# A change to a kernel

A Trainium2 kernel in Tile. Each change is traced through the code before it is run; then its result is given, and at the end why.

## The inputs

From the reference program:

~~~python
D_MODEL = 1024
BATCH = 1
SEQ = 1024
DEPTH = 1
MIX_WIDTH = D_MODEL
ATT_WIDTH = MIX_WIDTH // 2
GMLP_WIDTH = MIX_WIDTH - ATT_WIDTH
ATT_HEAD_DIM = 64
N_ATT_HEADS = ATT_WIDTH // ATT_HEAD_DIM
N_GMLP_GROUPS = 8
GMLP_GROUP_DIM = GMLP_WIDTH // N_GMLP_GROUPS
CHUNK = 128
Q_BLOCK = 128
D_FF = 2816
CONV_WIDTH = 3
EPS = 1e-6
Q_END = ATT_WIDTH
K_END = 2 * ATT_WIDTH
V_END = 3 * ATT_WIDTH
U_END = V_END + GMLP_WIDTH
G_END = U_END + GMLP_WIDTH
IN_COLS = G_END + N_ATT_HEADS
kernel_name = "fox_gmlp_convffn_hybrid"
_drawn_inputs = setup_inputs
def setup_inputs(seed: int = 0) -> dict:
    key = jax.random.key(seed)
    ks = jax.random.split(key, 16)
    f32 = jnp.float32
    x = jax.random.normal(ks[0], (BATCH, SEQ, D_MODEL), f32)
    norm_mix_g = 1.0 + 0.02 * jax.random.normal(ks[1], (DEPTH, D_MODEL), f32)
    w_in = jax.random.normal(ks[2], (DEPTH, D_MODEL, IN_COLS), f32) * D_MODEL ** -0.5
    b_forget = 2.0 + 0.5 * jax.random.normal(ks[3], (DEPTH, N_ATT_HEADS), f32)
    gmlp_norm_g = 1.0 + 0.02 * jax.random.normal(ks[4], (DEPTH, GMLP_WIDTH), f32)
    w_spatial = jax.random.normal(ks[5], (DEPTH, N_GMLP_GROUPS, CHUNK, CHUNK), f32) * CHUNK ** -0.5
    b_spatial = 1.0 + 0.1 * jax.random.normal(ks[6], (DEPTH, N_GMLP_GROUPS, CHUNK), f32)
    w_out = jax.random.normal(ks[7], (DEPTH, MIX_WIDTH, D_MODEL), f32) * MIX_WIDTH ** -0.5
    norm_ffn_g = 1.0 + 0.02 * jax.random.normal(ks[8], (DEPTH, D_MODEL), f32)
    w_up = jax.random.normal(ks[9], (DEPTH, D_MODEL, 2 * D_FF), f32) * D_MODEL ** -0.5
    conv_w = jax.random.normal(ks[10], (DEPTH, CONV_WIDTH, 2 * D_FF), f32) * CONV_WIDTH ** -0.5
    conv_b = 0.01 * jax.random.normal(ks[11], (DEPTH, 2 * D_FF), f32)
    w_down = jax.random.normal(ks[12], (DEPTH, D_FF, D_MODEL), f32) * D_FF ** -0.5
    norm_final_g = 1.0 + 0.02 * jax.random.normal(ks[13], (D_MODEL,), f32)
    return {"x": x, "norm_mix_g": norm_mix_g, "w_in": w_in, "b_forget": b_forget,
            "gmlp_norm_g": gmlp_norm_g, "w_spatial": w_spatial, "b_spatial": b_spatial,
            "w_out": w_out, "norm_ffn_g": norm_ffn_g, "w_up": w_up, "conv_w": conv_w,
            "conv_b": conv_b, "w_down": w_down, "norm_final_g": norm_final_g}
def setup_inputs(seed=0):
    import zlib
    import numpy as np
    out = dict(_drawn_inputs(seed))
    spreads = {}
    factors = {'norm_mix_g': 3.543,
     'gmlp_norm_g': 8.0,
     'norm_ffn_g': 4.552,
     'conv_b': 22.153,
     'norm_final_g': 7.537}
    for name, (base, spread) in spreads.items():
        noise = np.random.default_rng([zlib.crc32(name.encode()), seed]).standard_normal(out[name].shape)
        drawn = base * np.exp(spread * noise) if base else spread * noise
        out[name] = __import__('jax').numpy.asarray(drawn.astype(out[name].dtype))
    for name, factor in factors.items():
        out[name] = (out[name] * factor).astype(out[name].dtype)
    return out
~~~

## The kernel

This version passes the check below. Parts that the changes do not touch are left out, as marked.

~~~python
from contextlib import ExitStack
import concourse.bass as bass
import concourse.tile as tile
from concourse import mybir
from concourse.masks import make_identity
from concourse._compat import with_exitstack
F32 = mybir.dt.float32
F32R = mybir.dt.float32r
BF16 = mybir.dt.bfloat16
AF = mybir.ActivationFunctionType
ALU = mybir.AluOpType
AX = mybir.AxisListType
P = 128
# ... lines 14 to 24 left out
class Pace:
    def __init__(self, tc):
        self.tc, self.slot, self.ring, self.made, self.stacks, self.gone = tc, {}, {}, [], {}, {}
        self.place, self.held = None, {}
    def pool(self, p, side="left", ring=1):
        pace = self
        stack = self.stacks.setdefault(side, [])
        class Paced:
            under = stack[-1] if stack else None
            sizes, after = {}, ()
            def tile(self, shape, dt, tag=None, bufs=None, name=None, **kw):
                key = name
                if tag is not None:
                    bufs, n = bufs or ring, pace.ring.get((id(p), tag), 0)
                    pace.ring[id(p), tag] = n + 1
                    key = "%s.%d" % (tag, n % bufs) if bufs > 1 else tag
                    kw.update(tag=key, bufs=1)
                t = p.tile(shape, dt, name=name, **kw)
                size = 2 if dt == BF16 else 4
                for n in shape[1:]:
                    size *= n
                self.sizes[key] = max(self.sizes.get(key, 0), (size + 31) // 32 * 32)
                full = t.tensor.name if hasattr(t, "tensor") else t.name
                pace.slot[full] = self, key
                pace.made.append(full)
                return t
            def extent(self, key=None):
# ... lines 52 to 55 left out
                if side == "right":
                    top = self.under.extent()[0] if self.under else 1 << 20
                    low = top - sum(self.sizes.values())
                if key is None:
                    return low, low + sum(self.sizes.values())
# ... lines 61 to 64 left out
            def release(self):
                assert stack.pop() is self
                pace.gone.setdefault(side, []).append(self)
# ... lines 68 to 70 left out
        q.after = tuple(self.gone.get(side, ()))
        stack.append(q)
        return q
    def prior(self, uses):
        now, prev = {"sb": [], "psum": []}, {}
        for name in self.made:
            pool, key = self.slot[name]
            a, b = pool.extent(key)
            old, keep = set(), []
            for x, y, n in now[pool.space]:
# ... lines 81 to 84 left out
                else:
                    keep.append((x, y, n))
            now[pool.space] = keep + [(a, b, name)]
            prev[name] = set().union(*({n} if n in uses else prev[n] for n in old))
# ... lines 89 to 91 left out
    def note(self):
        self.place = len(self.tc.nc.cur_bb.bb.instructions)
    def hold(self):
        self.held[len(self.tc.nc.cur_bb.bb.instructions)] = self.place
    def plain(self):
        self.mark = len(self.tc.nc.cur_bb.bb.instructions)
    def view(self, a):
# ... lines 99 to 103 left out
        if t.name in self.slot:
            if self.slot[t.name][0].space == "psum":
# ... lines 106 to 124 left out
    def cost(self, i, eng):
# ... lines 126 to 132 left out
        sb = lambda a: a.bass_ap.tensor.name in self.slot and not self.psum(a)
# ... lines 134 to 141 left out
        if eng == "PE":
# ... lines 143 to 147 left out
        ptr = sum(1 for a in ins if size(a) == 1 and n > 1)
        if eng == "DVE":
# ... lines 150 to 158 left out
            if "TensorTensor" not in kind and len(full) < 2 and not ptr:
                d = n / (1.92 if all(sb(a) for a in ins + outs) else .96) + 150
            else:
                d = n / .96 + 146 + (60 if ptr else 0)
            quick = "TensorTensor" not in kind and len(full) < 2 and not ptr and n > 64 and all(sb(a) for a in ins + outs)
            return d - 80, d, 1 if quick or sum(1 for a in full if size(a) > 8 and sb(a)) >= 2 else 0
        if eng == "ACT":
            d = n / 1.2 + (160 if any(self.psum(a) for a in ins) else 195) + 100 * ptr
# ... lines 167 to 170 left out
    def bank(self, name):
        return name in self.slot and self.slot[name][0].space == "psum"
    def psum(self, a):
        s = self.slot.get(a.bass_ap.tensor.name)
        return s is not None and s[0].space == "psum"
    def settle(self, rounds=3):
        names = {mybir.EngineType.PE: "PE", mybir.EngineType.DVE: "DVE", mybir.EngineType.Activation: "ACT",
                 mybir.EngineType.Pool: "POOL", mybir.EngineType.SP: "SP"}
        ops, seen, uses, opens = [], {}, {}, {}
        tail, behind, order_deps, index = set(), {}, [], {}
        for j, i in list(enumerate(self.tc.nc.cur_bb.bb.instructions))[self.first:]:
            eng = names.get(i.engine)
            rd = [v for v in map(self.view, i.ins) if v]
            wr = [v for v in map(self.view, i.outs) if v]
            if eng is None or not wr:
                continue
            k = len(ops)
            index[j] = k
            if j in self.held:
                assert ops[index[self.held[j]]][1] == eng
                order_deps.append((k, index[self.held[j]]))
            if j >= self.mark:
                tail.add(k)
                if eng in behind:
                    order_deps.append((k, behind[eng]))
                behind[eng] = k
            if eng == "PE" and not i.start_tensor_calc:
                rd = rd + wr
            deps = set()
            for w, vs in ((False, rd), (True, wr)):
                for name, a, b, m, tile_ in vs:
                    old, keep, hits = seen.setdefault(name, []), [], 0
                    for o in old:
                        hit = o[2] < b and a < o[3] and o[4] & m
                        if hit and (w or o[1] or self.bank(name) and ops[o[0]][1] != eng):
                            deps.add(o[0])
                            hits += 1
                        if not (w and hit and a <= o[2] and o[3] <= b and not o[4] & ~m and tile_):
                            keep.append(o)
                    keep.append((k, w, a, b, m))
                    seen[name] = keep
                    if tile_:
                        uses.setdefault(name, set()).add(k)
                        if not hits:
                            opens.setdefault(name, set()).add(k)
            deps.discard(k)
            c = self.cost(i, eng)
            ops.append((i, eng, c, deps, SET.get(str(getattr(i, "func", "")).split(".")[-1], 0) if eng == "ACT" else 0))
        for x, y in order_deps:
            ops[x][3].add(y)
        prev = self.prior(uses)
        for name, ks in opens.items():
            for old in prev[name]:
                for k in ks:
                    ops[k][3].update(uses[old] - {k})
        whose = {}
        for name, ks in uses.items():
            whose.setdefault(self.slot[name][0], set()).update(ks)
        for p in {p: 0 for p, _ in self.slot.values()}:
            if p.after:
                ops.append((None, "TURN", (0, 0, 0), set().union(*(whose[q] for q in p.after)), 0))
                for k in whose[p]:
                    ops[k][3].add(len(ops) - 1)
        n = len(ops)
        succ = [[] for _ in range(n)]
        for k, o in enumerate(ops):
            for d in o[3]:
                succ[d].append(k)
        line, count = [k for k in range(n) if not ops[k][3]], [len(o[3]) for o in ops]
        for k in line:
            for q in succ[k]:
                count[q] -= 1
                if not count[q]:
                    line.append(q)
        assert len(line) == n, [(ops[k][0].name, str(ops[k][0])) for k in range(n) if count[k]][:4]
        at, t = [0.0] * n, 0.0
        for k, o in enumerate(ops):
            at[k] = t
            if o[1] == "PE":
                t += o[2][0]
        best = None
        for _ in range(rounds):
            due = [0.0] * n
            for k in reversed(line):
                o = ops[k]
# ... lines 256 to 259 left out
                for s in succ[k]:
                    d = min(d, due[s] - (o[2][0] if ops[s][1] == o[1] != "SP" else o[2][1] + HOP))
                due[k] = d
            order, start, end = self.run(ops, succ, due)
# ... lines 264 to 266 left out
        for eng, seq in best[1].items():
            for x, y in zip(seq, seq[1:]):
                self.tc.add_manual_dep(ops[y][0], ops[x][0].name, mybir.DependencyInfo(
                    mybir.DependencyClass.NoSync, mybir.DependencyReason.DATA), reason="order")
        return best[0]
    def run(self, ops, succ, due):
        n = len(ops)
        left = [len(o[3]) for o in ops]
        ready = [0.0] * n
        can = {e: [] for e in ("PE", "DVE", "ACT", "POOL", "SP", "TURN")}
# ... lines 277 to 282 left out
        for k in range(n):
            if not left[k]:
                can[ops[k][1]].append(k)
        while done < n:
            pick = None
            for e, ks in can.items():
# ... lines 289 to 292 left out
                if e == "PE":
                    sign = -NARROW if brief else NARROW
                    k = min((k for k in ks if ready[k] <= soon + LOOK[e]),
                            key=lambda k: (due[k] + (sign if ops[k][2][2] < 60 else 0.0), k))
                    s = max(f, ready[k], head + ops[k][2][2])
# ... lines 298 to 303 left out
            i, e, (cad, lat, x), deps, fn = ops[k]
            turn = e == "TURN"
# ... lines 306 to 324 left out
            if not turn:
                order[e].append(k)
            done += 1
            for q in succ[k]:
                r = s if turn or ops[q][1] == "TURN" else s + cad if ops[q][1] == e and not dma else fin + HOP
# ... lines 330 to 332 left out
                if not left[q]:
                    can[ops[q][1]].append(q)
        return order, start, end
SLACK, BACKLOG, NARROW = 30000.0, 3000.0, 600.0
LOOK = {"PE": 0.0, "DVE": 0.0, "ACT": 0.0, "POOL": 0.0, "SP": 0.0, "TURN": 0.0}
@with_exitstack
def block_kernel(ctx: ExitStack, tc: tile.TileContext, xT, xtok, wuv, wuw, wv, wqk, wf, cpk, xg, bfv,
# ... lines 340 to 342 left out
    pace = Pace(tc)
    cst = pace.pool(ctx.enter_context(tc.tile_pool(name="cst", bufs=1)))
    sml = pace.pool(ctx.enter_context(tc.tile_pool(name="sml", bufs=1)), ring=4)
    early = pace.pool(tc.alloc_tile_pool(name="early", bufs=1))
    raws = pace.pool(tc.alloc_tile_pool(name="raws", bufs=1, side="right"), "right")
    late = pace.pool(tc.alloc_tile_pool(name="late", bufs=1, side="right"), "right")
    drm = ctx.enter_context(tc.tile_pool(name="drm", bufs=1, space=bass.MemoryType.DRAM))
    psa = pace.pool(ctx.enter_context(tc.tile_pool(name="psa", bufs=1, space=bass.MemoryType.PSUM)), "psum")
    pace.start()
# ... lines 352 to 357 left out
    def nm(s):
        uid[0] += 1
        return f"{s}_{uid[0]}"
    BUFS = {"x1": 2, "x2": 2, "t3": 1, "t2": 1, "t01": 1, "V": 4, "H0": 1, "H1": 1, "H2": 1, "H3": 1, "G0": 1, "G1": 1, "G2": 1, "G3": 1, "wy": 2, "gg": 2,
# ... lines 362 to 388 left out
    for _ in range(WARM):
# ... lines 390 to 392 left out
    ident = cst.tile([P, P], F32, name="ident")
    make_identity(nc, ident)
# ... lines 395 to 399 left out
    pool.affine_select(out=b3, in_=b3, pattern=[[-8, 8], [0, 8]], compare_op=ALU.is_ge,
                       fill=0.0, base=0, channel_multiplier=1)
    fz = cst.tile([64, P], F32, name="fz")
    ng1 = cst.tile([P, 8], F32, name="ng1")
    rstd1 = cst.tile([P, 8], F32, name="rstd1")
    ss1 = cst.tile([P, 8], F32, name="ss1")
    bcol = cst.tile([64, 2], F32, name="bcol")
    qd = drm.tile([8, 2, 64, 1024], F32, name="qd")
    kd = drm.tile([8, 2, 64, 1024], F32, name="kd")
    rbd = drm.tile([8, P], F32, name="rbd")
    ncd = drm.tile([8, 1024], F32, name="ncd")
    zd = drm.tile([8, 1024], F32, name="zd")
    vd = drm.tile([2, P, 2, 512], F32, name="vd")
    hpd = drm.tile([8, P, 1024], F32, name="hpd")
    h2d = drm.tile([8, P, 1024], F32, name="h2d")
    hx = drm.tile([NFF // 2, 7, P, 512], F32, name="hx")
    rsd = drm.tile([8, 8, P], F32, name="rsd")
    def split_w(src, hl, hi_eng="act", lo_eng="dve"):
        h, l = hl
        if hi_eng == "act":
            act.copy(h, src)
        elif hi_eng == "pool":
            pool.tensor_copy(h, src)
        else:
            dve.tensor_copy(h, src)
        eng = dve if lo_eng == "dve" else pool
        return eng.tensor_tensor(out=l, in0=src, in1=f32(h), op=ALU.subtract)
    def xset(tags):
        return [sb(t, [P, 2, 2, 512], F32R) for t in tags]
    RAW = {n: [sb(t, [P, 2, 520 if n == "x11" else 512]) for t in tags] for n, tags in (
        ("x21", ("V", "V")), ("x11", ("H", "H")), ("x22", ("x1", "x2")), ("x12", ("t3", "t2")))}
    XS = {n: xset(tags) for n, tags in (("B11", ("V", "V")), ("T2", ("H", "H")), ("B21", ("x1", "x2")))}
    def xs(n, hl, k):
# ... lines 433 to 441 left out
    def load_x(n, k, row, hf):
        sp.dma_start(out=xr(n, k), in_=xT[hf, row])
    lo, hi = slice(0, 512), slice(512, 1024)
# ... lines 445 to 451 left out
    def own(n, src, k, row, cuts=(0, 512), g=None):
        g = gk(row) if g is None else g
        for a, b in zip(cuts, cuts[1:]):
            act.activation(xs(n, 0, k)[:, a:b], src[:, a:b], AF.Copy, scale=g)
            dve.scalar_tensor_tensor(out=xs(n, 1, k)[:, a:b], in0=src[:, a:b], scalar=g,
                                     in1=f32(xs(n, 0, k))[:, a:b], op0=ALU.mult, op1=ALU.subtract)
    def hl_of(n, j, src):
        act.copy(x2(n, 0, j), src)
        dve.tensor_tensor(out=x2(n, 1, j), in0=src, in1=f32(x2(n, 0, j)), op=ALU.subtract)
    tj = sb("G", [P, 2, 2, 512])
    tmp = [[sb("pt", [P, 2, 512]) for _ in range(3)], [sb("t01", [P, 2, 512]), tj[:, 0], tj[:, 1]]]
    ua = [sb("raw", [P, 2, 512]) for _ in range(4)]
# ... lines 464 to 475 left out
    wl = [sb("A", [P, 2, 2, 512]) for _ in range(2)]
# ... lines 477 to 482 left out
    for p_ in range(2):
        t = sb("G", [P, 2, 2, 512])
        for j in range(2):
            sp.dma_start(out=t[:, j], in_=wuw[2 * p_ + j])
            gb.append(t[:, j])
    vgt = [sb("G", [P, 4, 512]) for _ in range(2)]
    ut = [sb("A", [P, 4, 512]) for _ in range(2)]
    def tsplit(src, neg=False, hi_eng="act"):
        w = ring()
        if neg:
            act.activation(w[:, 0], src, AF.Copy, scale=-1.0)
            dve.scalar_tensor_tensor(out=w[:, 1], in0=src, scalar=-1.0, in1=f32(w[:, 0]),
                                     op0=ALU.mult, op1=ALU.subtract)
# ... lines 496 to 498 left out
    def tmul(banks, w, n, k, first, apart=False):
        ops = [(m, c) for m in range(4) for c in range(3)]
        for m, c in sorted(ops, key=lambda o: (o[1] > 0, o)) if apart else ops:
            ms = slice(m * P, (m + 1) * P)
# ... lines 503 to 510 left out
    B = [bank() for _ in range(4)]
    S = [sbank() for _ in range(4)]
    for k in range(4):
        w = tsplit(ua[k][:, 0, :], hi_eng="act" if k else "dve")
        if k == 0:
# ... lines 516 to 518 left out
            dve.tensor_scalar(out=ng1, in0=g1, scalar1=-1.0, scalar2=None, op0=ALU.mult)
# ... lines 520 to 525 left out
    for m in range(4):
        act.copy(vgt[0][:, m, :], B[m])
# ... lines 528 to 532 left out
    def t2_of(j):
        t1, t2, t3 = tmp[j]
        for c in range(2):
            k = 2 * j + c
            act.activation(t3[:, c], xr("x22", k), AF.Copy, scale=gk(4 + k))
            dve.scalar_tensor_tensor(out=t2[:, c], in0=t1[:, c], scalar=gk(k), in1=t3[:, c],
                                     op0=ALU.mult, op1=ALU.add)
# ... lines 540 to 542 left out
    hl_of("T2", 0, tmp[0][1])
    t2_of(1)
    values_low(2)
    hl_of("T2", 1, tmp[1][1])
# ... lines 547 to 550 left out
    def sum23(k):
        a11, a21, a22 = ua[k][:, 0, :], gb[k][:, 0, :], gb[k][:, 1, :]
        s2.append(sb("gg", [P, 512]))
# ... lines 554 to 565 left out
    for m in range(4):
        act.copy(ut[1][:, m, :], B[m])
# ... lines 568 to 574 left out
    for j in range(2):
        t1, t2, t3 = tmp[j]
        for c in range(2):
            k = 2 * j + c
            dve.scalar_tensor_tensor(out=t3[:, c], in0=xr("x12", k), scalar=gk(k, True), in1=t3[:, c],
                                     op0=ALU.mult, op1=ALU.add)
    XS["B22"] = xset(("t3", "t2"))
    for k in range(4):
        own("B22", xr("x22", k), k, 4 + k)
    XS["T3"] = xset(("x1", "x2"))
    for j in range(2):
        hl_of("T3", j, tmp[j][2])
    tprod(S, lambda k: ua[k][:, 0, :], "T3", True)
# ... lines 588 to 600 left out
    for j in range(2):
        t2 = tmp[j][1]
        for c in range(2):
            k = 2 * j + c
            dve.scalar_tensor_tensor(out=t2[:, c], in0=xr("x21", k), scalar=gk(4 + k, True), in1=t2[:, c],
                                     op0=ALU.mult, op1=ALU.add)
    XS["T4"] = xset(("V", "V"))
    for j in range(2):
        hl_of("T4", j, tmp[j][1])
# ... lines 610 to 621 left out
    def scale_row():
        pst = sbank()
        pe.transpose(pst[0:8, 0:P], rstd1, ident)
# ... lines 625 to 628 left out
    def product(ps, w, n, first):
        c = 0
        for k in range(4):
            ks = slice(k * P, (k + 1) * P)
# ... lines 633 to 662 left out
    def q1(i, tag):
# ... lines 664 to 666 left out
        act.copy(xu[i][:, 0, :], qa)
# ... lines 668 to 675 left out
    def forget():
# ... lines 677 to 680 left out
        dve.tensor_scalar(out=bcol[:, 1:2], in0=bcol[:, 0:1], scalar1=-1.0, scalar2=None, op0=ALU.mult)
        dve.tensor_tensor(out=wfa[:, 8:12, :], in0=wfa[:, 0:4, :], in1=wfa[:, 4:8, :], op=ALU.add)
        dve.tensor_scalar(out=wfa[:, 12:16, :], in0=wfa[:, 0:4, :], scalar1=-1.0, scalar2=None, op0=ALU.mult)
# ... lines 684 to 690 left out
        for hf in range(2):
            ps = sbank()
            ops = ([("B11", k, k) for k in range(4)] + [("B21", k, 4 + k) for k in range(4)] if hf == 0 else
                   [("B22", k, 8 + k) for k in range(4)] + [("T3", k, 12 + k) for k in range(4)])
            for i, (n, k, wi) in enumerate(ops):
# ... lines 696 to 699 left out
            act.copy(zh, ps[32:40, :])
            dve.tensor_tensor(out=zh, in0=ps[0:8, :], in1=zh, op=ALU.add)
            dve.tensor_tensor(out=zh, in0=zh, in1=rb[0:8, hf * 512:hf * 512 + 512], op=ALU.mult)
        sp.dma_start(out=zd, in_=zr)
    def forget_sums():
# ... lines 705 to 707 left out
        dve.scalar_tensor_tensor(out=z, in0=m, scalar=2.0, in1=z, op0=ALU.mult, op1=ALU.subtract)
# ... lines 709 to 723 left out
    def gate_work():
        for hf in (1, 0):
# ... lines 726 to 735 left out
            if not gg:
                gg.append(sb("gg", [P, 512]))
                sp.dma_start(out=gg[0], in_=ggain.to_broadcast((P, 512)))
            for t in range(4):
                v = vgt[hf][:, t, :]
                v3 = v.rearrange("p (g d) -> p g d", d=64)
                rt = r[:, t * 8:t * 8 + 8]
                dve.tensor_tensor(out=v3, in0=v3, in1=rt.unsqueeze(2).to_broadcast((P, 8, 64)), op=ALU.mult)
                yield
                dve.tensor_tensor(out=v, in0=v, in1=gg[0], op=ALU.mult)
                yield
    gw = gate_work()
    def gate(n):
        for _ in range(n):
            next(gw, None)
    for _ in gw:
# ... lines 752 to 754 left out
    def emit(t, dst, i, scale, parts):
        for o in parts:
            dve.scalar_tensor_tensor(out=t[:, 1, o], in0=t[:, 1, o], scalar=scale, in1=rb[:, o],
                                     op0=ALU.mult, op1=ALU.mult)
            act.copy(t[:, 0, o].bitcast(F32R), t[:, 1, o])
# ... lines 760 to 763 left out
    def vg_split(c):
        vgs.append(sb("H", [P, 2, 2, 8, 64], F32R))
        for hf in (1, 0):
# ... lines 767 to 769 left out
            act.copy(h, src)
            dve.tensor_tensor(out=l, in0=src, in1=f32(h), op=ALU.subtract)
    def head_loads(h):
        ab, nb = sb("x1", [P, 2, 1024], F32R), sb("x2", [P, 2, 1024], F32R)
# ... lines 774 to 781 left out
    def wv_load():
        t = sb("raw", [P, 2, 512])
        sp.dma_start(out=t, in_=wv[len(wvr)])
        wvr.append(t)
    def nxt_of(i):
# ... lines 787 to 792 left out
        W.append(w)
# ... lines 794 to 801 left out
    def qk_step(i, qa, nxt):
        w, t = W[i], xu[i]
        x1, u2 = t[:, 0, :], t[:, 1, :]
# ... lines 805 to 807 left out
        dve.tensor_tensor(out=u2, in0=qb, in1=x1, op=ALU.subtract)
        qc = psq("c")
        product(qc, w.w["S3"], "T3", True)
        dve.tensor_tensor(out=tk[:, 1, hi], in0=u2, in1=qc, op=ALU.subtract)
        w.split("S1")
        if i > 0:
            product(qa, w.w["A12"], "B21", False)
            act.copy(tq[:, 1, lo], qa)
        else:
            dve.tensor_tensor(out=tq[:, 1, lo], in0=q2, in1=x1, op=ALU.add)
# ... lines 818 to 829 left out
        dve.tensor_tensor(out=tk[:, 1, lo], in0=u2, in1=qc, op=ALU.subtract)
# ... lines 831 to 843 left out
        dve.tensor_tensor(out=tq[:, 1, hi], in0=qd_, in1=u2, op=ALU.subtract)
# ... lines 845 to 852 left out
    for _ in gw:
# ... lines 854 to 857 left out
    def evac_v(tt, ps):
        if tt % 2 == 0:
            V.append(sb("V", [P, 2, 8, 2, 64], F32R))
# ... lines 861 to 863 left out
        dve.scalar_tensor_tensor(out=v[:, tt % 2, :, 1, :], in0=p3, scalar=rstd1[:, tt:tt + 1],
                                 in1=f32(v[:, tt % 2, :, 0, :]), op0=ALU.mult, op1=ALU.subtract)
# ... lines 866 to 869 left out
    ws = [sb("wy", [P, 8, P], F32R) for _ in range(2)]
# ... lines 871 to 879 left out
    def spatial_out(g):
        ps = sps[g]
        for hf in range(2):
            u3 = ut[hf][:, :, g * 64:(g + 1) * 64]
            dve.scalar_tensor_tensor(out=u3, in0=ps[:, hf * 256:(hf + 1) * 256].rearrange("p (t d) -> p t d", d=64),
                                     scalar=bs[:, g:g + 1], in1=u3, op0=ALU.add, op1=ALU.mult)
# ... lines 886 to 888 left out
    def turn_a(c, hf):
# ... lines 890 to 892 left out
        for t in range(4):
            pe.transpose(ps[:, t * P:(t + 1) * P], ut[hf][:, t, c * P:(c + 1) * P], ident)
        tps[c, hf] = ps
        act.copy(sgT[c][:, 0, hf * 512:hf * 512 + 512], ps)
    def turn_b(c, hf):
        o, ps = slice(hf * 512, hf * 512 + 512), tps[c, hf]
        dve.tensor_tensor(out=sgT[c][:, 1, o], in0=ps, in1=f32(sgT[c][:, 0, o]), op=ALU.subtract)
    vds = []
    for p_ in range(2):
        vds.append(sb("pt", [P, 2, 512]))
        sp.dma_start(out=vds[p_], in_=vd[p_])
    SP_ = [4 + (pn["s"] + m) % 4 for m in range(4)]
    S = [sbank() for _ in range(4)]
    def lbank():
        return ring_bank("lg", (0, 1, 2))
    def tbank():
        return ring_bank("tr", (3, SP_[2]))
# ... lines 910 to 918 left out
    class Head:
        def __init__(self, h):
            self.h, self.p, self.hh = h, h // 2, h % 2
            self.A, self.B, self.ck, self.B2 = loaded.pop(h, None) or head_loads(h)
            self.rs = sml.tile([P, 8], F32, tag="rs", name=nm("rs"))
            self.pair, self.t, self.lg, self.pt, self.po, self.mn = {}, {}, {}, {}, {}, {}
        def select(self, j):
            w1, w2 = (j - j % 2 + 1) * P, (j - j % 2 + 2) * P
            if j % 2 == 0:
                self.pair[j // 2] = sb(TTAG[j // 2][self.hh], [P, 512 if j == 0 else w1 + w2])
            pair = self.pair[j // 2]
            t = self.t[j] = pair[:, 0:w1] if j % 2 == 0 else pair[:, w1:w1 + w2]
# ... lines 931 to 933 left out
        def logits(self, j, c):
            n = (j + 1) * P
            e = min(n, c + 512)
            qs = slice(j * P, (j + 1) * P)
# ... lines 938 to 948 left out
        def expo(self, j):
            act.activation(self.t[j], self.t[j], AF.Exp, bias=self.mn[j], scale=-1.0, accum_out=self.rs[:, j:j + 1])
        def turn(self, hf, k):
            o = max(0, k - 4 * hf) * P
            ps = tbank()
            for q in range(max(k, 4 * hf), 4 * hf + 4):
                pe.transpose(ps[:, (q - 4 * hf) * P:(q - 4 * hf + 1) * P], self.t[q][:, k * P:(k + 1) * P], ident)
            self.pt[hf, k] = (ps, o)
        def cast(self, hf, k):
            ps, o = self.pt[hf, k]
            pt = sb("pt", [P, 2, 512], F32R)
            act.copy(pt[:, 0, o:512], ps[:, o:512])
# ... lines 961 to 964 left out
        def weigh(self, hf, k):
            _, o, pt = self.pt[hf, k]
# ... lines 967 to 969 left out
            po = self.po[hf]
            for s, n in ((0, P), (1, 64)):
                for c in (0, 256) if s and not o else (o,):
                    e = 256 if s and not o and not c else 512
                    pe.matmul(po[0:n, c:e], lhs[:, 0:n], pt[:, s, c:e], start=(k == 0 and s == 0),
                              stop=(k == 4 * hf + 3 and s == 1), skip_group_check=True)
        def leave_a(self, hf):
            o, r = slice(hf * 512, hf * 512 + 512), slice(self.hh * 64, self.hh * 64 + 64)
            act.copy(attF[self.p][r, 0, o], self.po[hf][64:128, :])
        def leave_d(self, hf):
            o, r = slice(hf * 512, hf * 512 + 512), slice(self.hh * 64, self.hh * 64 + 64)
            pace.note()
            dve.tensor_tensor(out=attF[self.p][r, 0, o], in0=self.po[hf][0:64, :], in1=attF[self.p][r, 0, o], op=ALU.add)
        def sums_a(self):
            dve.reciprocal(self.rs, self.rs)
        def sums_b(self):
            self.ptr = tbank()
            pe.transpose(self.ptr[0:8, 0:P], self.rs, ident)
        def sums_c(self):
            rt = self.pair[0][0:8, 384:512]
            act.copy(rt, self.ptr[0:8, 0:P])
            act.dma_start(out=rsd[self.h], in_=rt)
            sp.dma_start(out=attF[self.p][self.hh * 64:self.hh * 64 + 64, 1, :],
                         in_=rsd[self.h].rearrange("a b -> (a b)").unsqueeze(0).to_broadcast((64, 1024)))
    def pair_end(p, eng):
        attT[p] = sb(("A", "A", "G0", "G2")[p], [P, 2, 1024], F32R)
        f = attF[p]
        for o in (slice(0, 512), slice(512, 1024)):
            if eng is dve:
                pace.hold()
            eng.tensor_tensor(out=f[:, 0, o], in0=f[:, 0, o], in1=f[:, 1, o], op=ALU.mult)
            yield
            (pool.tensor_copy if eng is pool else act.copy)(attT[p][:, 0, o], f[:, 0, o])
            yield
            eng.tensor_tensor(out=attT[p][:, 1, o], in0=f[:, 0, o], in1=f32(attT[p][:, 0, o]), op=ALU.subtract)
            yield
    class Gated:
        def __init__(self):
            self.q, self.done, self.w, self.hs = [(hf, tt) for hf in range(2) for tt in range(8)], [], {}, {}
            self.ops, self.raw = [], {}
            self.place = sb("t01", [P, 2, 512])
        def load_w(self, hf, kp):
            self.raw[hf, kp] = sb("raw", [P, 2, 512])
            sp.dma_start(out=self.raw[hf, kp], in_=wos[hf, kp])
        def split(self, hf, k):
            w = sb("whl", [P, 2, 512], F32R)
            split_w(self.raw[hf, k // 2][:, k % 2, :], (w[:, 0], w[:, 1]), "act", "pool")
# ... lines 1017 to 1021 left out
        def some(self, n):
            for m in range(n):
                if not self.ops:
# ... lines 1025 to 1028 left out
                    self.ops = [(u, k, i) for k in range(4) for i in range(3)]
                (u, k, i) = self.ops.pop(0)
# ... lines 1031 to 1035 left out
                ts_ = slice(tt * P, (tt + 1) * P)
# ... lines 1037 to 1040 left out
                if not self.ops:
                    self.done.append((u, self.bank))
# ... lines 1043 to 1050 left out
    def wo_load():
        for k in range(4):
            wraw.append(sb("raw", [P, 1024]))
            sp.dma_start(out=wraw[k], in_=woa[k])
    def wo_split(k, hf, lo_eng):
        if hf == 0:
            if k < 2:
                wo.append([sb("whl", [P, 2, 512], F32R) for _ in range(2)])
            else:
                t = sb(("G1", "G3")[k - 2], [P, 2, 1024], F32R)
                wo.append([t[:, :, j * 512:j * 512 + 512] for j in range(2)])
# ... lines 1062 to 1064 left out
    heads = [Head(0)]
# ... lines 1066 to 1069 left out
    for h, j, c in stream:
        if (h, j) not in picks:
            picks.append((h, j))
    def w1(k):
        return tsplit(wvr[k][:, 1, :])
    def tm(i):
        if i < 4:
            tmul(S, w0[i], "T3", i, True)
# ... lines 1078 to 1080 left out
    def piece():
# ... lines 1082 to 1084 left out
        if (j, c) == (0, 0) and 0 < h < 7:
            heads.append(Head(h + 1))
        while nsel[0] < len(picks) and nsel[0] <= picks.index((h, j)) + 1 and picks[nsel[0]][0] < len(heads):
            heads[picks[nsel[0]][0]].select(picks[nsel[0]][1])
            nsel[0] += 1
        heads[h].logits(j, c)
        lates.append((h, j, c))
    def finish_piece():
        for h, j, c in lates:
            if heads[h].least(j, c):
                exps.append((h, j))
        lates.clear()
    def run_exps():
        for h, j in exps:
            heads[h].expo(j)
# ... lines 1100 to 1102 left out
    for i in range(8):
# ... lines 1104 to 1108 left out
        if 1 <= i <= 4:
            spatial_out(2 * i - 2)
            spatial_out(2 * i - 1)
            w1s.append(w1(i - 1))
# ... lines 1113 to 1115 left out
        if i == 4:
# ... lines 1117 to 1119 left out
            heads.append(Head(1))
        for _ in range((0, 0, 1, 1, 1, 2, 2, 2)[i]):
# ... lines 1122 to 1131 left out
    for _ in range(1):
# ... lines 1133 to 1137 left out
    for s in range(STEPS + BEHIND + 1):
        h, g = divmod(s, 12)
        if g == 0 and h % 2 == 0 and h < 8:
            attF[h // 2] = sb(("t2", "t3")[h // 2 % 2], [P, 2, 1024])
        b = s - BEHIND
        bh, bg = divmod(b, 12)
        hf, k = GROUPS[bg]
        ends = 0 <= b < STEPS and k == 4 * hf + 3
        gated.leave()
        if ends:
            heads[bh].weigh(hf, k)
            heads[bh].leave_a(hf)
            heads[bh].leave_d(hf)
        if s < STEPS:
            heads[h].turn(*GROUPS[g])
            heads[h].cast(*GROUPS[g])
        run_exps()
        if s < STEPS:
            heads[h].lows(*GROUPS[g])
        piece()
        finish_piece()
        if g == 2 and h < 8:
            heads[h].sums_a()
        for m in {0: (0, 1, 2), 1: (3,)}.get(s, ()):
            evac_v(4 + m, S[m])
        acc += FILL_RATE
        acc -= gated.some(int(acc))
        if 0 <= b < STEPS and not ends:
            heads[bh].weigh(hf, k)
        if g == 3 and h < 8:
            heads[h].sums_b()
            heads[h].sums_c()
        if s == 20:
            gated.load_w(1, 0)
            gated.load_w(1, 1)
        if s in (27, 51, 85):
            pe_gen = pair_end((27, 51, 85).index(s), pool)
        if s in range(27, 33) or s in range(51, 57) or s in range(85, 91):
            next(pe_gen)
        if s == 54:
            wo_load()
        if 91 <= s < 95:
            wo_split((s - 91) // 2, (s - 91) % 2, "dve")
        if 95 <= s < 97:
            wo_split(2, s - 95, "pool")
        if s == 97:
            end = pair_end(3, dve)
        if s in (97, 98):
            next(end)
    for _ in end:
        pass
    for hf in range(2):
# ... lines 1190 to 1192 left out
    upl = pace.pool(tc.alloc_tile_pool(name="upl", bufs=1, reuse_waits="tile"))
    xtp = pace.pool(tc.alloc_tile_pool(name="xtp", bufs=1, reuse_waits="tile"))
    g2b = xtp.tile([P, 1024], F32, name="g2b")
    sp.dma_start(out=g2b, in_=g2r.to_broadcast((P, 1024)))
    XB = {}
    def xb_tile(pool_, n):
        XB[n] = pool_.tile([P, 2, 4, 512], F32R, tag="x" + n, bufs=1, name="x" + n)
    for n in ("B11", "B21", "T2", "T3"):
        xb_tile(upl, n)
    def ut_(pool_, tag, shape, dt, bufs):
        return pool_.tile(shape, dt, tag=tag, bufs=bufs, name=nm(tag))
    xt = {n: xtp.tile([P, 4, 512], F32, tag="xt" + n, name="xt" + n) for n in ("B11", "B21", "B22")}
    AHEAD = 2
    def upw_a(i):
# ... lines 1207 to 1209 left out
        def split(names):
            for n in names:
                t = ut_(upl, "wha", [P, 2, 512], F32R, 4)
# ... lines 1213 to 1216 left out
    def upw_b(i, out, inplace=False):
# ... lines 1218 to 1221 left out
        if inplace:
            s = [a21, ut_(upl, "sg", [P, 512], F32, 4), a11, a12]
# ... lines 1224 to 1226 left out
        else:
            s = [ut_(upl, "sg", [P, 512], F32, 4) for _ in range(4)]
# ... lines 1229 to 1233 left out
        def split(names):
            for n in names:
                t = ut_(upr, "whb", [P, 2, 512], F32R, 6)
# ... lines 1237 to 1242 left out
    def wmm(tt, hf, ps, ks_):
        ts_ = slice(tt * P, (tt + 1) * P)
# ... lines 1245 to 1252 left out
    def hadd(tt, hf, ps):
        o = slice(hf * 512, hf * 512 + 512)
        dve.tensor_tensor(out=h2[tt][:, o], in0=ps, in1=h2[tt][:, o], op=ALU.add)
    def norm2(tt):
        xn[tt] = ut_(xtp, "xn", [P, 1024], F32, 2)
# ... lines 1258 to 1261 left out
        dve.scalar_tensor_tensor(out=xn[tt], in0=h2[tt], scalar=r, in1=g2b, op0=ALU.mult, op1=ALU.mult)
        sp.dma_start(out=h2d[tt], in_=h2[tt])
    def lo_of(n, c, src):
        dve.tensor_tensor(out=XB[n][:, 1, :, c], in0=src, in1=f32(XB[n][:, 0, :, c]), op=ALU.subtract)
    def hl_of(n, c, src):
        act.copy(XB[n][:, 0, :, c], src)
        lo_of(n, c, src)
    def flip(tt):
        c = slice((tt % 4) * P, (tt % 4) * P + P)
        pp = []
        for kh in range(2):
            ps = sbank()
            for j in range(4):
                k = 4 * kh + j
                pe.transpose(ps[:, j * P:(j + 1) * P], xn[tt][:, k * P:(k + 1) * P], ident)
            pp.append(ps.rearrange("p (k t) -> p k t", k=4))
        if tt < 4:
            for n, p3 in (("B11", pp[0]), ("B21", pp[1])):
                act.copy(XB[n][:, 0, :, c], p3)
                act.copy(xt[n][:, :, c], p3)
            for n, p3 in (("B11", pp[0]), ("B21", pp[1])):
                lo_of(n, c, p3)
            return
        b11, b21, b22 = (xt[n][:, :, c] for n in ("B11", "B21", "B22"))
        t3 = ut_(xtp, "t3", [P, 4, P], F32, 1)
        t2 = ut_(xtp, "t2", [P, 4, P], F32, 1)
        act.copy(b22, pp[1])
        dve.tensor_tensor(out=b11, in0=b11, in1=pp[0], op=ALU.subtract)
        dve.tensor_tensor(out=t3, in0=b22, in1=pp[0], op=ALU.subtract)
        dve.tensor_tensor(out=t2, in0=b22, in1=b11, op=ALU.add)
        hl_of("T2", c, t2)
        hl_of("T3", c, t3)
        dve.tensor_tensor(out=b21, in0=t2, in1=b21, op=ALU.subtract)
    WA = [upw_a(i) for i in range(AHEAD)]
    W = [WA[0][1](("A11", "A12"))]
    first = (0, 4, 1, 5)
    banks8 = {(tt, hf): (bank() if hf == 0 else sbank()) for tt in first for hf in range(2)}
    for tt in first:
        for hf in range(2):
            wmm(tt, hf, banks8[tt, hf], (0, 1, 2))
    W.append(WA[1][1](("A11", "A12")))
    WB = [upw_b(0, W[0], True), upw_b(1, W[1], True)]
    prev = None
    for tt in (0, 4, 1, 5, 2, 3, 6, 7):
        hload(tt)
        for hf in range(2):
            if tt in first:
                wmm(tt, hf, banks8[tt, hf], (3,))
                hadd(tt, hf, banks8[tt, hf])
# ... lines 1311 to 1319 left out
    upr = pace.pool(tc.alloc_tile_pool(name="upr", bufs=1, side="right", reuse_waits="tile"), "right")
    for n in ("T1", "T4", "B22"):
        xb_tile(upr, n)
    def product(ps, w, xb, first, last):
        n = 0
        for k in range(4):
            ks = slice(k * P, (k + 1) * P)
            for wi, xi in ((0, 0), (0, 1), (1, 0)):
                pe.matmul(ps, w[:, wi, ks], xb[:, xi, k, :], start=(first and n == 0), stop=(n == 11),
                          skip_group_check=True)
                n += 1
    def psq(tag):
        return bank() if tag in "ab" else sbank()
    ahead = []
    for i in range(AHEAD):
        for j in range(2):
            q = psq("a")
            product(q, W[i]["A11" if j == 0 else "A12"], XB["B11" if j == 0 else "B21"], True, True)
            ahead.append(q)
        if i == 0:
            flip(7)
            WB[0](("S2", "S3"))
    def late_sum(n, src):
        for j in range(2):
            k = slice(2 * j, 2 * j + 2)
            act.copy(XB[n][:, 0, k, :], xt[src][:, k, :])
            dve.tensor_tensor(out=XB[n][:, 1, k, :], in0=xt[src][:, k, :], in1=f32(XB[n][:, 0, k, :]), op=ALU.subtract)
    late_sum("T1", "B11")
    WB[0](("S1",))
    late_sum("T4", "B21")
    late_sum("B22", "B22")
    HID = [None] * NFF
    def up_a(i, w):
        qa = psq("a")
        x1 = ut_(pst_[0], "u", [P, 512], F32, 5)
        ha = ut_(pst_[0], "h", [P, 1024], F32, 3)
        product(qa, w["A11"], XB["B11"], True, True)
        act.copy(x1, qa)
        return qa, x1, ha
    def up_a2(i, w, st):
        qa, x1, ha = st
        product(qa, w["A12"], XB["B21"], False, True)
        act.copy(ha[:, 0:512], qa)
    def conv(h, c, ch):
        w = [cp[:, C_CW + ch * 3 + t:C_CW + ch * 3 + t + 1] for t in range(3)]
        act.activation(c, h, AF.Identity, bias=cp[:, C_CB + ch:C_CB + ch + 1], scale=w[2])
        dve.scalar_tensor_tensor(out=c[:, 1:1024], in0=h[:, 0:1023], scalar=w[1], in1=c[:, 1:1024],
                                 op0=ALU.mult, op1=ALU.add)
        dve.scalar_tensor_tensor(out=c[:, 2:1024], in0=h[:, 0:1022], scalar=w[0], in1=c[:, 2:1024],
                                 op0=ALU.mult, op1=ALU.add)
    def up_b(i, w, st, early_a2, nxt):
        qa, x1, ha = st
        pp = pst_[0]
        qb = psq("c" if i == 0 else "b")
        product(qb, w["S2"], XB["T2"], True, True)
        next(nxt)
        u2 = ut_(pp, "u", [P, 512], F32, 5)
        dve.tensor_tensor(out=u2, in0=qb, in1=x1, op=ALU.subtract)
        qc = psq("c")
        product(qc, w["S3"], XB["T3"], True, True)
        u3 = ut_(pp, "u", [P, 512], F32, 5)
        dve.tensor_tensor(out=u3, in0=u2, in1=qc, op=ALU.subtract)
        if not early_a2:
            up_a2(i, w, st)
        qd_ = psq("d")
        product(qd_, w["S1"], XB["T1"], True, True)
        hg = ut_(pp, "h", [P, 1024], F32, 3)
        dve.tensor_tensor(out=hg[:, 512:1024], in0=u3, in1=qd_, op=ALU.subtract)
        product(qc, w["A22"], XB["T4"], False, True)
        dve.tensor_tensor(out=hg[:, 0:512], in0=u2, in1=qc, op=ALU.subtract)
        ahead_ = i in (1, 2)
        if ahead_:
            product(qd_, w["S4"], XB["B22"], False, True)
        st = next(nxt)
        cg = ut_(pp, "cg", [P, 1024], F32, 1)
        conv(hg, cg, NFF + i)
        next(nxt)
        act.activation(cg, cg, AF.Silu)
        if not ahead_:
            product(qd_, w["S4"], XB["B22"], False, True)
        dve.tensor_tensor(out=ha[:, 512:1024], in0=qd_, in1=u2, op=ALU.subtract)
        ca = ut_(pp, "ca", [P, 1024], F32, 3)
        conv(ha, ca, i)
        dve.tensor_tensor(out=ca, in0=ca, in1=cg, op=ALU.mult)
# ... lines 1404 to 1407 left out
            sp.dma_start(out=hx[p_, 0], in_=ca[:, 0:512])
        else:
            sp.dma_start(out=hx[p_, 1], in_=ca[:, 0:512])
            sp.dma_start(out=hx[p_, 2], in_=ca[:, 512:1024])
            e, o = HID[i - 1], ca
            s = [ut_(pp, "hs", [P, 512], F32, 3) for _ in range(4)]
            dve.tensor_tensor(out=s[0], in0=e[:, 512:1024], in1=o[:, 512:1024], op=ALU.add)
            dve.tensor_tensor(out=s[1], in0=s[0], in1=e[:, 0:512], op=ALU.add)
            dve.tensor_tensor(out=s[2], in0=e[:, 0:512], in1=e[:, 512:1024], op=ALU.add)
            dve.tensor_tensor(out=s[3], in0=s[1], in1=o[:, 0:512], op=ALU.add)
            for j in range(4):
                sp.dma_start(out=hx[p_, 3 + j], in_=s[j])
        return st
    xtp.release()
    pst_ = [pace.pool(tc.alloc_tile_pool(name="pst", bufs=1, reuse_waits="tile"))]
    def waited(i):
        x1 = ut_(pst_[0], "u", [P, 512], F32, 5)
        ha = ut_(pst_[0], "h", [P, 1024], F32, 3)
        act.copy(x1, ahead[2 * i])
        dve.tensor_tensor(out=ha[:, 0:512], in0=ahead[2 * i + 1], in1=x1, op=ALU.add)
        return None, x1, ha
    st = waited(0)
    WB[0](("A22", "S4"))
    def nxt_of(i):
        if i + 1 == NFF:
            while True:
                yield None
        if i + 1 < AHEAD:
            w, wb = W[i + 1], WB[i + 1]
            wa = lambda names: None
        else:
            w, wa = upw_a(i + 1)
            wb = upw_b(i + 1, w)
            W.append(w)
# ... lines 1442 to 1452 left out
    pst_[0].release()
    dn = pace.pool(tc.alloc_tile_pool(name="dn", bufs=1, reuse_waits="tile"))
# ... lines 1455 to 1458 left out
    RING = {"xr": (upl, "sg", 4), "xh": (upl, "wha", 4), "wh": (upr, "whb", 6)}
    def dt_(tag, shape, dt):
        p_, t, n = RING[tag]
        return ut_(p_, t, shape, dt, n)
    wd, big = [], []
    for p_, n in ((upl, "B11"), (upl, "T2"), (upl, "B21"), (upl, "T3"), (upr, "T1"), (upr, "T4"), (upr, "B22")):
        t = ut_(p_, "x" + n, [P, 2, 4, 512], F32, 1)
        for j in range(2):
            (wd if len(wd) < NP else big).append(t[:, j])
# ... lines 1468 to 1471 left out
    def dprod(xn_, wsrc, bk, first, wb=None, tail=1):
# ... lines 1473 to 1483 left out
        def step(m, p_, xh, wh, cs=slice(0, 512), at=None):
            ms = slice(m * P, (m + 1) * P)
            for n, (xi, wi) in enumerate(((0, 0), (0, 1), (1, 0))):
# ... lines 1487 to 1509 left out
    def t3(p_):
# ... lines 1511 to 1517 left out
    lo, hi = slice(0, 512), slice(512, 1024)
    def first_half(tt, j):
        dve.tensor_scalar(out=ssb[:, tt:tt + 1], in0=ssf[:, tt, j:j + 1], scalar1=1.0 / 1024, scalar2=EPS,
                          op0=ALU.mult, op1=ALU.add)
    dprod("A11", blk(0), 0, True, 0)
    x1, x3, u2 = ([t[:, m, :] for m in range(4)] for t in big)
    for m in range(4):
        act.copy(x1[m], banks[m])
# ... lines 1526 to 1530 left out
    for m in range(4):
        act.copy(x3[m], banks[4 + m])
    dprod("A12", blk(2), 0, False, 2)
    for m in range(4):
        dve.tensor_tensor(out=y[m][:, lo], in0=banks[m], in1=y[m][:, lo], op=ALU.add)
        act.activation(u2[m], y[m][:, lo], AF.Square, accum_out=ssf[:, m, 0:1])
# ... lines 1537 to 1545 left out
    def finish(tt, done):
# ... lines 1547 to 1551 left out
        for c in range(0, 512, n):
            d, t = slice(done.start + c, done.start + c + n), slice(todo.start + c, todo.start + c + n)
            act.activation(y[tt][:, d], y[tt][:, d], AF.Copy, scale=r)
            dve.scalar_tensor_tensor(out=y[tt][:, t], in0=y[tt][:, t], scalar=r, in1=gfb[:, t],
                                     op0=ALU.mult, op1=ALU.mult)
        sp.dma_start(out=out[tt * P:(tt + 1) * P, :], in_=y[tt])
    def gain(tt, half):
        dve.tensor_tensor(out=y[tt][:, half], in0=y[tt][:, half], in1=gfb[:, half], op=ALU.mult)
    for m in range(4):
        dve.tensor_tensor(out=u2[m], in0=banks[m], in1=x1[m], op=ALU.subtract)
        dve.tensor_tensor(out=y[m][:, hi], in0=y[m][:, hi], in1=u2[m], op=ALU.subtract)
        act.activation(x1[m], y[m][:, hi], AF.Square, accum_out=ssf[:, m, 1:2])
        gain(m, lo)
        finish(m, lo)
        dve.tensor_tensor(out=y[4 + m][:, lo], in0=y[4 + m][:, lo], in1=u2[m], op=ALU.add)
    dprod("S3", t3, 4, True)
    for m in range(4):
        dve.tensor_tensor(out=u2[m], in0=u2[m], in1=banks[4 + m], op=ALU.subtract)
        dve.tensor_tensor(out=y[4 + m][:, hi], in0=y[4 + m][:, hi], in1=u2[m], op=ALU.add)
# ... lines 1571 to 1574 left out
    pace.plain()
    qs = [slice(c, c + 256) for c in range(0, 1024, 256)]
    rows = [slice(tt * P, (tt + 1) * P) for tt in range(8)]
# ... lines 1578 to 1586 left out
    def scaled(tt, cs):
        dve.scalar_tensor_tensor(out=y[tt][:, cs], in0=y[tt][:, cs], scalar=ssf[:, tt, 0:1], in1=gfb[:, cs],
                                 op0=ALU.mult, op1=ALU.mult)
    def rest(tt, cs):
        act.activation(y[tt][:, cs], y[tt][:, cs], AF.Copy, scale=ssf[:, tt, 0:1])
    def store(eng, tt, cs):
        eng.dma_start(out=out[rows[tt], cs], in_=y[tt][:, cs])
    for tt in (4, 5):
# ... lines 1595 to 1601 left out
        store(sp, tt, slice(0, 1024))
# ... lines 1603 to 1612 left out
    dve.scalar_tensor_tensor(out=ssb[:, 7:8], in0=ssf[:, 7, 1:2], scalar=1.0 / 1024, in1=ssb[:, 7:8],
                             op0=ALU.mult, op1=ALU.add)
# ... lines 1615 to 1617 left out
    dve.scalar_tensor_tensor(out=x3[3][:, qs[1]], in0=y[7][:, qs[1]], scalar=1.0, in1=y[7][:, qs[1]],
                             op0=ALU.mult, op1=ALU.mult, accum_out=ssf[:, 7, 0:1])
# ... lines 1620 to 1628 left out
    pace.settle()
    dn.release()
    upl.release()
# ... lines 1632 to 1670 left out
~~~

## The check

Each version is built for the chip and then run in the instruction-level simulator with its race detector on. The run must end, and the outputs must be finite and agree with the reference within bounds. A version can fail by a data race, a semaphore race, a deadlock, NaN or inf, wrong values, a read of memory that it has not written, or a refusal by the build. The simulator fills memory that was never written with NaN and refuses most reads of bytes that still belong to an earlier tile. Tile gives a tile its slot at its first write; tiles of one tag take their slots in the order in which the code first writes them, while other ready work may be reordered; a deadlock over slots is found when the kernel is built.

## Change 1, to the kernel above

~~~diff
--- before.py
+++ after.py
@@ -226,11 +226,6 @@
         whose = {}
         for name, ks in uses.items():
             whose.setdefault(self.slot[name][0], set()).update(ks)
-        for p in {p: 0 for p, _ in self.slot.values()}:
-            if p.after:
-                ops.append((None, "TURN", (0, 0, 0), set().union(*(whose[q] for q in p.after)), 0))
-                for k in whose[p]:
-                    ops[k][3].add(len(ops) - 1)
         n = len(ops)
         succ = [[] for _ in range(n)]
         for k, o in enumerate(ops):
~~~

### Trace

1. There is one hunk, in `Pace.settle`. It deletes the loop that, for each pool with a non-empty `p.after`, appended a pseudo-op `(None, "TURN", (0, 0, 0), ...)`. That op depended on every instruction of the pools in `after`, and every instruction of pool `p` depended on it. No tile, tag, shape, bank or instruction operand changes. Only the per-engine order emitted by `add_manual_dep` can change.

2. Leftover names. `whose` is still built and is no longer read, which is harmless. `can` in `run` still has the key `"TURN"`, now an empty list. `LOOK["TURN"]` and `turn = e == "TURN"` remain valid. The handling of an empty list lies in the omitted lines 289 to 292. Most other lists also become empty during a run, so an empty one is an ordinary case. No crash is visible here.

3. Pools affected. `q.after = tuple(self.gone.get(side, ()))` is filled only by earlier releases on the same side. `cst`, `sml`, `early`, `raws` and `late` are created before any release. `upl` and `xtp` come after the head loop, `upr` follows on the right, and `pst` and `dn` come later. `xtp.release()` precedes `pst_`, and `pst_[0].release()` precedes `dn`. So `pst` certainly had a TURN over `xtp`, and `dn` one over `xtp` and `pst`. The releases of `early` and `late` are in omitted lines, but `upl` and `upr` follow in their place.

4. Do byte overlaps lose their order? `prior` walks all tiles by address: `a, b = pool.extent(key)` compared with the ranges in `now`. `settle` then adds `ops[k][3].update(uses[old] - {k})` for each opening write. An instruction that opens `pst`'s `u` still follows all uses of the `xtp` tiles beneath it. Data dependencies on shared bytes stay in the graph, and Tile adds its own semaphores. A race or a stale read does not follow from the deletion.

5. What did TURN add beyond step 4? In `run`, the ready time is `r = s if turn or ops[q][1] == "TURN" else s + cad ... else fin + HOP`. A TURN becomes ready at its predecessors' start times, not at their ends, and it passes its own time on unchanged. It therefore said nothing about data completion. It said that every instruction of the released pool must be issued, in schedule order, before any instruction of the new pool. That is the shape of an allocation rule: a new pool takes over the stack region once the old pool's users have been placed.

6. Does the resulting order now change? Take `sp.dma_start(out=g2b, ...)`. It reads only an input and writes a new `xtp` tile, so its only dependencies are the users of the bytes beneath it. A released `early` tile whose last use falls well before the last head leaves such a DMA ready while `pair_end(3, dve)` and the final heads still run. `run` selects by readiness and due time, so an otherwise idle SP can take it early. The same applies at `xtp` to `pst`: `waited(0)` writes `u` once its bank and the bytes below are free, while other `xtp` readers such as `late_sum` may be unplaced.

7. Is an early pick fatal? `settle` fixes each engine's sequence as a chain: `for x, y in zip(seq, seq[1:])` with `add_manual_dep(... NoSync ...)`. Suppose engine E has new-pool instruction N before old-pool instruction O. N needs its slot, which by step 5's rule needs O placed; O needs N placed by the chain. That is a cycle, and a deadlock over slots is found when the kernel is built.

8. Could `reuse_waits="tile"` dissolve the cycle? The pools carry it, and the address bookkeeping of `prior` fits waiting per tile. If allocation followed overlapping tiles only, step 4's edges would suffice and the order would be legal. The printed code does not say what that argument does. Against this stands the start-time rule of step 5, which would be pointless if completion edges per tile covered everything. The point stays open, leaning towards the cycle.

9. The local graph check. `assert len(line) == n` tests only the modelled graph. Removing nodes and edges cannot create a cycle there, so it will not report the problem; the cycle would appear in Tile's own scheduling.

10. Weighing. Values, space and operand legality are untouched, and data order is retained by step 4. The exposed fault is an issue order that crosses a pool boundary, turned into a hard chain by step 7. The forecast is a deadlock found at build. The remaining chance of a pass rests on per-tile reuse together with the `prior` edges.

Verdict before the run: it deadlocks (chance of passing: 24 in 100).

### Result

The version deadlocked.

~~~text
DeadlockException: Deadlock detected!
  line 1662, in kernel: with tile.TileContext(nc) as tc:
~~~

## Why change 1 failed

Another version passed the same check. Against the failing version (the hunks that bear on the fault; 7 others are left out):

~~~diff
--- before.py
+++ after.py
@@ -226,6 +226,11 @@
         whose = {}
         for name, ks in uses.items():
             whose.setdefault(self.slot[name][0], set()).update(ks)
+        for p in {p: 0 for p, _ in self.slot.values()}:
+            if p.after:
+                ops.append((None, "TURN", (0, 0, 0), set().union(*(whose[q] for q in p.after)), 0))
+                for k in whose[p]:
+                    ops[k][3].add(len(ops) - 1)
         n = len(ops)
         succ = [[] for _ in range(n)]
         for k, o in enumerate(ops):
~~~

The deleted loop in `settle` made every instruction of a pool `p` follow every instruction of the released pools in `p.after`. Without it, `run` is held across a pool change only by the data edges and by the edges `prior` derives from overlapping bytes. An instruction of a later pool whose own bytes are free can then be placed ahead of instructions of a released pool on the same engine.

`settle` fixes that sequence: `for x, y in zip(seq, seq[1:])` feeds `add_manual_dep` with a NoSync edge. If Tile makes the new pool's first write wait for releases that need the old pool's later instructions, and the chain puts one of those behind that write, neither can be issued. The message, `Deadlock detected!` at `with tile.TileContext(nc) as tc:`, fits a stop during scheduling but names no pool, tile or engine pair, so which pair is unknown; `xtp` to `pst` or `dn` is likely among the candidates.

The hunk shown of the repair puts the loop back, so the fixed order again respects pool turnover. That cures the order rather than hiding a report. The deciding rule comes from the code (TURN edges plus the chain) and the message; the exact wait behind `reuse_waits="tile"` is inferred.

On a chip. The build stops while the instructions are being ordered, so no program exists and nothing reaches a chip.

The trace in hindsight. Steps 5 to 7 decided it: TURN ordered issue across pools, and the chain hardened an order that lacked it. Step 5 holds for the printed code: the counts in `left` keep a TURN from being picked until every instruction of the released pools has been appended to `order`, and keep an instruction of the new pool out of `can` until that TURN is done. Step 6 guessed the candidate instructions, since the selection lines are left out, and step 7 rested on the rule inferred in step 5. The result settles the doubt of step 8: per-tile reuse with the `prior` edges was not enough. It also bears out step 9, as the stop came at the `TileContext` line and not at `assert len(line) == n`. Which pair of instructions closes the cycle stays open.

To carry over. When a change removes ordering edges from code that fixes per-engine order by manual dependencies, check whether the remaining byte-overlap edges still keep instructions of a released pool ahead of those of the pool that replaces it, because data safety alone does not rule out a slot deadlock.
